# A change to a kernel

A Trainium2 kernel in raw Bass. Each change is traced through the code before it is run; then its result is given, and at the end why.

## The inputs

From the reference program:

~~~python
D_MODEL = 1024
BATCH = 1
SEQ = 1024
DEPTH = 2
DEC_BATCH = 8
DEC_SEQ = 4
PAST_LEN = 2048
PAGE_SIZE = 128
HEAD_DIM = 128
SB_HEADS = 12
BRANCH_WIDTH = 1536
MEM_HEADS = 4
MEM_WIDTH = 512
MIX_WIDTH = 2048
MEM_LEN = 256
POOL_WINDOWS = (2, 4, 8, 16)
POOL_GROUPS = 4
POOL_GROUP_WIDTH = 384
POOL_STATE_LEN = 15
POOL_IN_WIDTH = 4096
SB_IN_WIDTH = 7168
SB_BIAS_INIT = -7.0
Q_BLOCK = 128
RMS_EPS = 1e-6
N_POOL_LAYERS = (DEPTH + 1) // 2
N_SB_LAYERS = DEPTH // 2
kernel_name = "hybrid_pool_stickbreak_memory_decode_step"
_drawn_inputs = setup_inputs
def setup_inputs(seed: int = 0) -> dict:
    key = jax.random.key(seed)
    ks = jax.random.split(key, 21)
    f32 = jnp.float32
    n_pages = PAST_LEN // PAGE_SIZE
    n_used = DEC_BATCH * n_pages
    n_phys = n_used + n_used // 4
    def nrm(k, shape, scale=1.0):
        return jax.random.normal(k, shape, f32) * scale
    page_table = jax.random.permutation(ks[7], n_phys)[:n_used].reshape(DEC_BATCH, n_pages).astype(jnp.int32)
    return {
        "x_prompt": nrm(ks[0], (BATCH, SEQ, D_MODEL)),
        "x_sample": nrm(ks[1], (DEC_BATCH, DEC_SEQ, D_MODEL)),
        "cache_mem_k": nrm(ks[2], (DEPTH, DEC_BATCH, MEM_LEN, MEM_HEADS, HEAD_DIM)),
        "cache_mem_v": nrm(ks[3], (DEPTH, DEC_BATCH, MEM_LEN, MEM_HEADS, HEAD_DIM)),
        "state_pool": nrm(ks[4], (N_POOL_LAYERS, DEC_BATCH, POOL_STATE_LEN, BRANCH_WIDTH)),
        "cache_sb_k": nrm(ks[5], (N_SB_LAYERS, n_phys, PAGE_SIZE, SB_HEADS, HEAD_DIM)),
        "cache_sb_v": nrm(ks[6], (N_SB_LAYERS, n_phys, PAGE_SIZE, SB_HEADS, HEAD_DIM)),
        "page_table": page_table,
        "mem_prompt": nrm(ks[8], (BATCH, MEM_LEN, D_MODEL)),
        "norm_g": 1.0 + nrm(ks[9], (DEPTH, D_MODEL), 0.05),
        "w_in_pool": nrm(ks[10], (N_POOL_LAYERS, D_MODEL, POOL_IN_WIDTH), D_MODEL ** -0.5),
        "w_pool_grp": nrm(ks[11], (N_POOL_LAYERS, POOL_GROUPS, POOL_GROUP_WIDTH, POOL_GROUP_WIDTH), POOL_GROUP_WIDTH ** -0.5),
        "pool_scale": 1.0 + nrm(ks[12], (N_POOL_LAYERS, BRANCH_WIDTH), 0.05),
        "w_in_sb": nrm(ks[13], (N_SB_LAYERS, D_MODEL, SB_IN_WIDTH), D_MODEL ** -0.5),
        "sb_bias": SB_BIAS_INIT + nrm(ks[19], (N_SB_LAYERS, SB_HEADS), 0.3),
        "mem_norm_g": 1.0 + nrm(ks[14], (DEPTH, D_MODEL), 0.05),
        "w_mem_kv": nrm(ks[15], (DEPTH, D_MODEL, 2 * MEM_WIDTH), D_MODEL ** -0.5),
        "mem_q_g": 1.0 + nrm(ks[16], (DEPTH, HEAD_DIM), 0.05),
        "mem_k_g": 1.0 + nrm(ks[17], (DEPTH, HEAD_DIM), 0.05),
        "w_out": nrm(ks[18], (DEPTH, MIX_WIDTH, D_MODEL), MIX_WIDTH ** -0.5),
    }
def setup_inputs(seed=0):
    import zlib
    import numpy as np
    out = dict(_drawn_inputs(seed))
    spreads = {}
    factors = {'cache_sb_k': 3.065, 'pool_scale': 2.769, 'sb_bias': 8.0, 'mem_q_g': 8.0}
    for name, (base, spread) in spreads.items():
        noise = np.random.default_rng([zlib.crc32(name.encode()), seed]).standard_normal(out[name].shape)
        drawn = base * np.exp(spread * noise) if base else spread * noise
        out[name] = __import__('jax').numpy.asarray(drawn.astype(out[name].dtype))
    for name, factor in factors.items():
        out[name] = (out[name] * factor).astype(out[name].dtype)
    return out
~~~

## The kernel

This version passes the check below. Parts that the changes do not touch are left out, as marked.

~~~python
from contextlib import ExitStack
import concourse.bass as bass
from concourse import mybir
F32 = mybir.dt.float32
F32R = mybir.dt.float32r
I32 = mybir.dt.int32
ALU = mybir.AluOpType
ACT = mybir.ActivationFunctionType
AX_X = mybir.AxisListType.X
P = 128
D = 1024
KD = D // P
SEQ = 1024
NB_S, T_S = 8, 4
# ... lines 15 to 18 left out
TILES = SEQ // P
# ... lines 20 to 36 left out
class Kit:
# ... lines 38 to 45 left out
    def sem(self, name):
        handle = self.nc.alloc_semaphore(name=self.tag + name)
        self.sems.append(handle)
        return handle
# ... lines 50 to 67 left out
def setup_phase(nc, c, A):
    with ExitStack() as ctx:
# ... lines 70 to 76 left out
        loaded, made, turned, kept, steps = (k.sem(n) for n in ("loaded", "made", "turned", "kept", "steps"))
# ... lines 78 to 97 left out
                                 base=0, pattern=[[-1, P]], channel_multiplier=1).then_inc(made, 1)
                gp.affine_select(out=c["before"][:, :], in_=c["ones"][:, :], compare_op=ALU.is_gt, fill=0.0,
                                 base=0, pattern=[[1, P]], channel_multiplier=-1).then_inc(made, 1)
                gp.affine_select(out=c["neg"][:, :], in_=c["neg"][:, :], compare_op=ALU.is_gt, fill=NEG,
                                 base=0, pattern=[[1, P]], channel_multiplier=-1).then_inc(made, 1)
                keep = c["keep_new"][:, :].rearrange("p (b t) -> p b t", t=T_S)
                gp.affine_select(out=keep, in_=c["ones"][0:SAMPLES, 0:SAMPLES].rearrange("p (b t) -> p b t", t=T_S),
                                 compare_op=ALU.is_ge, fill=0.0, base=0, pattern=[[-T_S, NB_S], [0, T_S]],
                                 channel_multiplier=1).then_inc(steps, 1)
                gp.wait_ge(steps, 5)
                gp.affine_select(out=keep, in_=keep, compare_op=ALU.is_gt, fill=0.0, base=0,
                                 pattern=[[T_S, NB_S], [1, T_S]], channel_multiplier=-1).then_inc(made, 1)
            @block.tensor
            def _(pe):
                pe.wait_ge(made, 5)
                pe.wait_ge(loaded, 96)
                pe.transpose(bank[0][:, 0:NV], rows[0:NV, :], c["ident"][0:NV, 0:NV])
                pe.matmul(bank[1][:, 0:2 * HD + HEADS], c["ones"][0:1, :], row0[:, :], start=True,
                          stop=True).then_inc(turned, 1)
            @block.vector
            def _(dve):
                dve.wait_ge(steps, 3)
                dve.tensor_copy(posf[:, :], pos[:, :]).then_inc(kept, 1)
                dve.wait_ge(kept, 1)
                dve.reciprocal(rec[:, :], posf[:, :]).then_inc(kept, 1)
                dve.wait_ge(kept, 2)
                for g, w in enumerate(WINDOWS):
                    dve.tensor_scalar(c["short"][:, g, :], rec[:, :], float(w), 1.0, ALU.mult, ALU.max).then_inc(kept, 1)
                dve.wait_ge(turned, 1)
                dve.tensor_copy(c["vec"][:, :], bank[0][:, 0:NV]).then_inc(kept, 1)
                dve.tensor_copy(c["rowb"][:, :], bank[1][:, 0:2 * HD + HEADS]).then_inc(kept, 1)
                dve.wait_ge(made, 5)
                dve.tensor_scalar(c["neg_new"][:, :], c["keep_new"][:, :], 1.0, -NEG, ALU.subtract,
                                  ALU.mult).then_inc(kept, 1)
def norm_phase(nc, c, A, hT_hi, hT_lo, source, i):
    with ExitStack() as ctx:
        k = Kit(nc, ctx, f"n{i}_")
        grow = k.sb("grow", [P, D])
        x = k.sb("x", [P, TILES + 1, D])
        xn = k.sb("xn", [P, 2, D])
        junk = k.sb("junk", [P, D])
        ss = k.sb("ss", [P, 4 * (TILES + 1)])
        bank = k.ps("bank", 4)
        loaded = [k.sem(f"loaded{i}") for i in range(TILES + 1)]
        squared, mean, root, inv, normed, turned, hi, lo = (
            k.sem(n) for n in ("squared", "mean", "root", "inv", "normed", "turned", "hi", "lo"))
        gained = k.sem("gained")
        four = lambda t: t.rearrange("p (k m) -> p k m", k=4)
        N = TILES + 1
        col = lambda what, t: ss[:, what * N + t:what * N + t + 1]
        tok = lambda t: t * P if t < TILES else LAST
        with nc.Block() as block:
            @block.sync
            def _(sp):
                for t in range(N):
                    if t == 4:
                        load_ahead(sp, c, 0, A["w_in_sb"][0][:, 0:KU])
                    if t == 1:
                        sp.dma_start(grow[:, :], A["norm_g"][i].partition_broadcast(P)).then_inc(gained, 16)
                    pieces = source(t)
                    for r0, r1, src in pieces:
                        sp.dma_start(x[r0:r1, t, :], src).then_inc(loaded[t], 32 // len(pieces))
            @block.scalar
            def _(act):
                def evacuate(t):
                    for q in range(2):
                        act.wait_ge(turned, 2 * t + q + 1)
                        if t == N - 1 and q == 0:
                            act.wait_ge(lo, 2 * t)
                        act.activation(hT_hi[:, 4 * q:4 * q + 4, tok(t):tok(t) + P], four(bank[2 * (t % 2) + q][:, :]),
                                       ACT.Copy).then_inc(hi, 1)
                for t in range(N):
                    act.wait_ge(loaded[t], 32)
                    if t >= 1:
                        act.wait_ge(squared, t)
                    act.activation(junk[:, :], x[:, t, :], ACT.Square, accum_out=col(0, t)).then_inc(squared, 1)
                    act.wait_ge(mean, t + 1)
                    act.activation(col(2, t), col(1, t), ACT.Sqrt).then_inc(root, 1)
                    if t >= 1:
                        evacuate(t - 1)
                    if t == 3:
                        high_ahead(act, c, 0, KU)
                evacuate(N - 1)
            @block.vector
            def _(dve):
                def rest(t):
                    for q in range(2):
                        dve.wait_ge(hi, 2 * t + q + 1)
                        dve.tensor_tensor(hT_lo[:, 4 * q:4 * q + 4, tok(t):tok(t) + P], four(bank[2 * (t % 2) + q][:, :]),
                                          hT_hi[:, 4 * q:4 * q + 4, tok(t):tok(t) + P].bitcast(F32),
                                          ALU.subtract).then_inc(lo, 1)
                for t in range(N):
                    dve.wait_ge(squared, t + 1)
                    dve.tensor_scalar(col(1, t), col(0, t), 1.0 / D, EPS, ALU.mult, ALU.add).then_inc(mean, 1)
                    dve.wait_ge(root, t + 1)
                    dve.reciprocal(col(3, t), col(2, t)).then_inc(inv, 1)
                    dve.wait_ge(inv, t + 1)
                    if t >= 2:
                        dve.wait_ge(turned, 2 * t - 2)
                    if t == 0:
                        dve.wait_ge(gained, 16)
                    dve.scalar_tensor_tensor(out=xn[:, t % 2, :], in0=x[:, t, :], scalar=col(3, t), in1=grow[:, :],
                                             op0=ALU.mult, op1=ALU.mult).then_inc(normed, 1)
                    if t >= 1:
                        rest(t - 1)
                    if t == 3:
                        low_ahead(dve, c, 0, KU)
                rest(N - 1)
            @block.tensor
            def _(pe):
                for t in range(N):
                    pe.wait_ge(normed, t + 1)
                    if t >= 2:
                        pe.wait_ge(lo, 2 * (t - 1))
                    for kk in range(KD):
                        ins = pe.transpose(bank[2 * (t % 2) + kk // 4][:, (kk % 4) * P:(kk % 4 + 1) * P],
                                           xn[:, t % 2, kk * P:(kk + 1) * P], c["ident"][:, :])
                        if kk % 4 == 3:
                            ins.then_inc(turned, 1)
def front_phase(nc, c, A, O, S, hT_hi, hT_lo, source):
    with ExitStack() as ctx:
        k = Kit(nc, ctx, "f_")
        NX, WC = 3, 2 * P
        x = k.sb("x", [P, NX, D])
# ... lines 222 to 224 left out
        ss = k.sb("ss", [P, 4 * (TILES + 1)])
# ... lines 226 to 240 left out
        xl = [k.sem(f"xl{n}") for n in range(NX)]
        wl = [k.sem(f"wl{n}") for n in range(2)]
        s = {n: k.sem(n) for n in (
            "gl squared mean root inv normed turned hi lo ml msq mmean mroot minv mnormed mturned mkept whi wlo thi tlo "
            "made ksq kmean kroot kinv kout kturned ktev vout stored").split()}
        N = TILES + 1
        col = lambda what, t: ss[:, what * N + t:what * N + t + 1]
        tok = lambda t: t * P if t < TILES else LAST
        four = lambda t: t.rearrange("p (k m) -> p k m", k=4)
        after = {1: [("A", 0)], 2: [("W", 0)], 3: [("W", 1), ("T", 0)], 4: [("P", 0), ("W", 2), ("P", 1)],
                 5: [("K", 0), ("P", 2), ("W", 3)], 6: [("P", 3), ("W", 4), ("V", 0)],
                 7: [("W", 5), ("T", 1), ("P", 4), ("P", 5), ("W", 6)],
                 8: [("K", 1), ("P", 6), ("W", 7), ("X", 0), ("P", 7), ("V", 1)]}
        with nc.Block() as block:
# ... lines 255 to 305 left out
            def _(act):
# ... lines 307 to 351 left out
                for t in range(N):
# ... lines 353 to 366 left out
                    for what, n in after.get(t, ()):
# ... lines 368 to 370 left out
                        elif what != "P":
                            {"A": memory_norm, "W": weights, "T": memory_turned, "K": key_norm, "V": values}[what](n)
            @block.vector
            def _(dve):
# ... lines 375 to 423 left out
                for t in range(N):
# ... lines 425 to 439 left out
                    for what, n in after.get(t, ()):
                        if what == "X":
                            low_ahead(dve, c, 0, KU)
                        elif what not in "PV":
                            {"A": memory_norm, "W": weights, "T": memory_turned, "K": key_norm}[what](n)
            @block.tensor
            def _(pe):
# ... lines 447 to 456 left out
                def product(q):
                    i, n, half = q // 4, q % 4 // 2, q % 2
# ... lines 459 to 461 left out
                    for j in range(MJ):
                        if half == 0 and n == 1:
                            pe.wait_ge(s["kout"], MJ * i + j + 1)
                        if half == 0 and n == 0 and i:
                            pe.wait_ge(s["vout"], j + 1)
                        for kk in range(KD):
                            ins = product3(pe, mb[j][:, half * WC:(half + 1) * WC], mT_hi[:, kk, j * P:(j + 1) * P],
# ... lines 469 to 492 left out
                for t in range(N):
                    turn(t)
                    for what, n in after.get(t, ()):
                        if what in "APK":
                            {"A": memory_norm, "P": product, "K": key_norm}[what](n)
def pool_phase(nc, c, A, O, S, hT_hi, hT_lo):
    with ExitStack() as ctx:
# ... lines 500 to 506 left out
        up = k.sb("up", [P, GB, EXT])
# ... lines 508 to 516 left out
        wl = [k.sem(f"wl{i}") for i in range(2)]
        names = ("whi wlo wgl uready uevac stl zeroed sturned pooled mixed mready sums tailt tailc stored "
                 "ystored carried").split()
        s = {n: k.sem(n) for n in names}
# ... lines 521 to 531 left out
        with nc.Block() as block:
# ... lines 533 to 659 left out
            def _(pe):
# ... lines 661 to 670 left out
                for g in range(GROUPS):
                    for half in range(2):
                        pe.wait_ge(s["wlo"] if g + half else c["ahead_lo"], 2 * g + half if g + half else 1)
                        for m in range(GB):
                            blk = 3 * half + m
                            for n in range(NT):
# ... lines 677 to 680 left out
                                for kk in range(KD):
                                    ins = product3(pe, bank[(blk % 2) * 3 + n][:, 0:TT],
                                                   w_hi[half][:, kk, m * P:(m + 1) * P], w_lo[half][:, kk, m * P:(m + 1) * P],
# ... lines 684 to 706 left out
def memory_attention_phase(nc, c, A, O, S, yT, i, w_src, q0, g0, hT_hi, hT_lo, hctx, following):
    with ExitStack() as ctx:
# ... lines 709 to 720 left out
        NC = TILES * MH + 1
        bank = k.ps("bank", 8)
        wl = [k.sem(f"wl{n}") for n in range(2)]
        kl = [k.sem(f"kl{n}") for n in range(3)]
        names = "ktr own whi wlo ready evac squares padded sqready".split()
        s = {n: k.sem(n) for n in names}
# ... lines 727 to 822 left out
        vl = [k.sem(f"vl{n}") for n in range(BL)]
        names = ("msq mean root inv rs kev ksc score mxs nbs ex rec nrm nrmP "
                 "kevD tr ptA ptD pv ym smx snb sex srec snrm str_ spt spv sve sel sym stored").split()
        s.update({n: k.sem(n) for n in names})
# ... lines 827 to 832 left out
        with nc.Block() as block:
            @block.sync
            def _(sp):
# ... lines 836 to 849 left out
                sp.wait_ge(s["ym"], TILES - 1)
# ... lines 851 to 853 left out
                sp.wait_ge(s["ym"], TILES)
# ... lines 855 to 857 left out
            def _(act):
# ... lines 859 to 879 left out
                for t in range(TILES):
                    turned_probs(act, t)
                    if t + 2 < TILES:
# ... lines 883 to 893 left out
            def _(dve):
# ... lines 895 to 912 left out
                def maxima(t):
                    for half in range(2):
                        dve.wait_ge(s["score"], 2 * t + half + 1)
                        ins = dve.reduce_max(mx[:, t % 2, 2 * half:2 * half + 2],
                                             bank[2 * (t % 2) + half][:, :].rearrange("p (h m) -> p h m", h=2), AX_X)
# ... lines 918 to 943 left out
                for t in range(TILES):
# ... lines 945 to 949 left out
                    if t + 1 < TILES:
                        weights(t + 1)
                    if t + 2 < TILES:
                        maxima(t + 2)
                    if t == TILES - 1:
# ... lines 955 to 960 left out
            def _(gp):
                for t in range(TILES):
# ... lines 963 to 967 left out
            def _(pe):
                pe.wait_ge(s["sqready"], BG * MH)
                for t in range(TILES):
# ... lines 971 to 1039 left out
                for t in range(TILES):
# ... lines 1041 to 1058 left out
                    if t + 2 < TILES:
# ... lines 1060 to 1069 left out
                    if t == TILES - 2:
# ... lines 1071 to 1082 left out
class OutAhead:
    def __init__(self, nc, ctx, c, A, S, i, arena):
        self.k, self.c, self.A, self.S, self.i, self.arena = Kit(nc, ctx, f"of{i}_", "right"), c, A, S, i, arena
        self.order = list(range(KM)) if i == 0 else list(range(10)) + [12, 13, 14, 15, 10, 11]
        self.early, self.late = [([(0, 4), (4, 8), (8, 12)], (12, 16)), ([(0, 5), (5, 10), (12, 16)], (10, 12))][i]
    def allocate(self):
# ... lines 1089 to 1097 left out
        self.wl = [k.sem(f"wl{n}") for n in range(RAW)]
        self.samples = arena.samples
        self.whi, self.wlo, self.yl, self.yhi, self.ylo, self.sl, self.gated = (
            k.sem(n) for n in ("whi", "wlo", "yl", "yhi", "ylo", "sl", "gated"))
    def weights(self, sp, at):
        j = self.order[at]
        sp.dma_start(self.w[at % RAW], self.A["w_out"][self.i, j * P:(j + 1) * P, :]).then_inc(self.wl[at % RAW], 16)
    def rows(self, sp, r, signal):
        sp.dma_start(self.y[:, r[0]:r[1], :], self.S[f"yT{self.i}"][r[0]:r[1], :, 0:P].rearrange("k p t -> p k t")
                     ).then_inc(signal, 16)
    def sample_rows(self, sp, a, b):
        sp.dma_start(self.samples[:, a:b, :], self.S[f"yT{self.i}"][a:b, :, SEQ:T].rearrange("k p t -> p k t")
                     ).then_inc(self.sl, 16)
    def fetch(self, sp):
        for at in range(SPLIT):
            self.weights(sp, at)
        self.sample_rows(sp, 0, HEADS)
        for r in self.early:
            self.rows(sp, r, self.yl)
        for at in range(SPLIT, RAW):
            self.weights(sp, at)
    def fetch_part(self, sp, n):
        if n < SPLIT:
            self.weights(sp, n)
        elif n < SPLIT + len(self.early):
            self.rows(sp, self.early[n - SPLIT], self.yl)
            if n == SPLIT:
                self.sample_rows(sp, HEADS, KM)
        else:
            for at in range(SPLIT, RAW):
                self.weights(sp, at)
    def high(self, act, t):
        n = t - 2
        if 0 <= n < SPLIT:
            act.wait_ge(self.wl[n], 16)
            act.activation(self.w_hi[n][:, :], self.w[n], ACT.Copy).then_inc(self.whi, 1)
        if SPLIT <= n < SPLIT + len(self.early):
            act.wait_ge(self.yl, 16 * len(self.early))
            a, b = self.early[n - SPLIT]
            act.activation(self.y_hi[:, a:b, :], self.y[:, a:b, :], ACT.Copy).then_inc(self.yhi, 1)
    def low(self, dve, t):
        n = t - 2
        if 0 <= n < SPLIT:
            dve.wait_ge(self.whi, n + 1)
            dve.tensor_tensor(self.w_lo[n][:, :], self.w[n], self.w_hi[n][:, :].bitcast(F32), ALU.subtract
                              ).then_inc(self.wlo, 1)
        if SPLIT <= n < SPLIT + len(self.early):
            dve.wait_ge(self.yhi, n - SPLIT + 1)
            a, b = self.early[n - SPLIT]
            dve.tensor_tensor(self.y_lo[:, a:b, :], self.y[:, a:b, :], self.y_hi[:, a:b, :].bitcast(F32), ALU.subtract
                              ).then_inc(self.ylo, 1)
def out_phase(nc, c, A, yT, i, source, target, sample_in, sample_out, begun):
    with ExitStack() as ctx:
        k = Kit(nc, ctx, f"o{i}_")
        w, wl, y = begun.w, begun.wl, begun.y
        w_hi = begun.w_hi + [k.sb(f"w_hi{n}", [P, D], F32R) for n in range(SPLIT, KM)]
        w_lo = begun.w_lo + [k.sb(f"w_lo{n}", [P, D], F32R) for n in range(SPLIT, KM)]
        y_hi = [begun.y_hi, k.sb("y_hi1", [P, KM, P], F32R)]
        y_lo = [begun.y_lo, k.sb("y_lo1", [P, KM, P], F32R)]
        x = k.sb("x", [P, 2, D])
        CT = P // SAMPLES
        DC = D // CT
        xs = k.sb("xs", [P, DC])
        bank = k.ps("bank", 4)
        sbank = k.ps("sbank")
        xl = [k.sem(f"xl{n}") for n in range(2)]
        ol = [k.sem(f"ol{n}") for n in range(2)]
        s = {n: k.sem(n) for n in "yl yhi ylo ready added xsl made sadded stored".split()}
        N = TILES
        tok = lambda t: t * P
        part_of = lambda t: slice(0, KM) if t else slice(*begun.late)
        with nc.Block() as block:
            @block.sync
            def _(sp):
                def load_x(t):
                    if t >= 2:
                        sp.wait_ge(ol[t % 2], 16 * (t // 2))
                    sp.dma_start(x[:, t % 2, :], source(t)).then_inc(xl[t % 2], 16)
                def load_y(t):
                    sp.wait_ge(s["ylo"], t)
                    sp.dma_start(y[:, :, :], yT[:, :, tok(t):tok(t) + P].rearrange("k p t -> p k t")).then_inc(s["yl"], 16)
                    load_x(t)
                begun.rows(sp, begun.late, s["yl"])
                if i == 0:
                    begun.sample_rows(sp, HEADS, KM)
                for at in range(RAW, KM):
                    sp.wait_ge(begun.wlo, at - RAW + 1)
                    sp.wait_ge(s["made"], at - RAW + 1)
                    begun.weights(sp, at)
                    if at == 2 * RAW:
                        load_y(1)
                load_x(0)
                for m in range(CT):
                    sp.dma_start(xs[m * SAMPLES:(m + 1) * SAMPLES, :], sample_in[:, m * DC:(m + 1) * DC]
                                 ).then_inc(s["xsl"], 16)
                for t in range(N):
                    sp.wait_ge(s["added"], 2 * t + 2)
                    sp.dma_start(target(t), x[:, t % 2, :]).then_inc(ol[t % 2], 16)
                    if t + 2 < N:
                        load_y(t + 2)
                    if t == 1:
                        sp.wait_ge(s["sadded"], 1)
                        for m in range(CT):
                            sp.dma_start(sample_out[:, m * DC:(m + 1) * DC], xs[m * SAMPLES:(m + 1) * SAMPLES, :]
                                         ).then_inc(s["stored"], 16)
                sp.wait_ge(s["stored"], 16 * CT)
                for n in range(2):
                    sp.wait_ge(ol[n], 16 * ((N - n + 1) // 2))
            @block.scalar
            def _(act):
                def part(t):
                    act.wait_ge(s["yl"], 16 * (t + 1))
                    if t >= 2:
                        act.wait_ge(s["ready"], 2 * (t - 1))
                    r = part_of(t)
                    act.activation(y_hi[t % 2][:, r, :], y[:, r, :], ACT.Copy).then_inc(s["yhi"], 1)
                for at in range(SPLIT, KM):
                    if at == RAW:
                        part(0)
                    if at == KM - 3:
                        part(1)
                    act.wait_ge(wl[at % RAW], 16 * (at // RAW + 1))
                    act.activation(w_hi[at][:, :], w[at % RAW], ACT.Copy).then_inc(begun.whi, 1)
                for t in range(2, N):
                    part(t)
            @block.vector
            def _(dve):
                def rest(t):
                    dve.wait_ge(s["yhi"], t + 1)
                    r = part_of(t)
                    dve.tensor_tensor(y_lo[t % 2][:, r, :], y[:, r, :], y_hi[t % 2][:, r, :].bitcast(F32),
                                      ALU.subtract).then_inc(s["ylo"], 1)
                for at in range(SPLIT, KM):
                    if at == RAW:
                        rest(0)
                    if at == KM - 3:
                        rest(1)
                    dve.wait_ge(begun.whi, at + 1)
                    dve.tensor_tensor(w_lo[at][:, :], w[at % RAW], w_hi[at][:, :].bitcast(F32), ALU.subtract
                                      ).then_inc(begun.wlo, 1)
                for t in range(N):
                    if t and t + 1 < N:
                        rest(t + 1)
                    if t == 1:
                        dve.wait_ge(s["xsl"], 16 * CT)
                        dve.wait_ge(s["made"], KM)
                        dve.tensor_tensor(xs[:, :], sbank[:, 0:DC], xs[:, :], ALU.add).then_inc(s["sadded"], 1)
                    dve.wait_ge(xl[t % 2], 16 * (t // 2 + 1))
                    for half in range(2):
                        dve.wait_ge(s["ready"], 2 * t + half + 1)
                        a = x[:, t % 2, half * 512:(half + 1) * 512]
                        dve.tensor_tensor(a, bank[2 * (t % 2) + half][:, :], a, ALU.add).then_inc(s["added"], 1)
            @block.tensor
            def _(pe):
                def sample_product(at):
                    kk = begun.order[at]
                    if i == 0:
                        pe.wait_ge(begun.sl, 16 if kk < HEADS else 32)
                    elif kk < HEADS:
                        pe.wait_ge(begun.gated, 1)
                    else:
                        pe.wait_ge(begun.sl, 16)
                    pe.wait_ge(wl[at % RAW], 16 * (at // RAW + 1))
                    for m in range(CT):
                        ins = pe.matmul(sbank[m * SAMPLES:(m + 1) * SAMPLES, 0:DC], begun.samples[:, kk, :],
                                        w[at % RAW][:, m * DC:(m + 1) * DC], start=at == 0, stop=at == KM - 1)
                    ins.then_inc(s["made"], 1)
                for t in range(N):
# ... lines 1266 to 1271 left out
                    for at, kk in enumerate(begun.order):
# ... lines 1273 to 1278 left out
                        for half in range(2):
                            n = slice(half * 512, (half + 1) * 512)
                            ins = product3(pe, bank[2 * (t % 2) + half][:, :], y_hi[t % 2][:, kk, :],
# ... lines 1282 to 1285 left out
def in_phase(nc, c, A, O, S, hT_hi, hT_lo):
    with ExitStack() as ctx:
# ... lines 1288 to 1292 left out
        krows = k.sb("krows", [P, 2, TILES, P])
# ... lines 1294 to 1298 left out
        wl = [k.sem(f"wl{n}") for n in range(2)]
        sl = [k.sem(f"sl{n}") for n in range(2)]
        kl = [k.sem(f"kl{n}") for n in range(2)]
        vl = [k.sem(f"vl{n}") for n in range(VR)]
        s = {n: k.sem(n) for n in "whi wlo ready evac turned rowed vready vevac".split()}
# ... lines 1304 to 1310 left out
        N = TILES + 1
        tok = lambda t: t * P if t < TILES else LAST
# ... lines 1313 to 1322 left out
        with nc.Block() as block:
# ... lines 1324 to 1343 left out
            def _(gp):
                for u in range(VU):
# ... lines 1346 to 1348 left out
                    if t < TILES:
# ... lines 1350 to 1463 left out
class StickAhead:
    def __init__(self, nc, ctx, c, A, O, S, arena, out):
        self.arena, self.out = arena, out
        self.k, self.c, self.A, self.O, self.S = Kit(nc, ctx, "bf_", "right"), c, A, O, S
    def allocate(self):
# ... lines 1469 to 1479 left out
        self.kl = [k.sem(f"kl{n}") for n in range(NK)]
        self.vl = [k.sem(f"vl{n}") for n in range(NV)]
        self.paged, self.scored, self.rest, self.queried, self.added = (
            k.sem(n) for n in ("paged", "scored", "rest", "queried", "added"))
    def allocate_rest(self, k):
        self.vpage += [k.sb(f"vpage{n}", [P, BW]) for n in range(NV - 2, NV)]
        self.gh = k.sb("gh", [P, 2, SEQ])
        self.vh = k.sb("vh", [P, 2, TILES, HD])
# ... lines 1488 to 1504 left out
        A, S = self.A, self.S
# ... lines 1506 to 1511 left out
        sp.wait_ge(self.paged, 16)
        for n in range(NK):
            self.keys(sp, n)
        for n in range(NV - 2):
            self.values(sp, n)
    def fetch_rest(self, sp):
        O, S = self.O, self.S
        sp.dma_start(self.vh[:, 0, :, :], O["sbv_p"][0, 0, :, 0, :].rearrange("(t p) d -> p t d", p=P)
                     ).then_inc(self.rest, 16)
        sp.dma_start(self.gh[:, 0, :], S["gT"][0, :, 0:SEQ]).then_inc(self.rest, 16)
        sp.dma_start(self.kn[:, :, :], S["kT"][:, :, SEQ:T].rearrange("h p t -> p h t")).then_inc(self.added, 16)
        sp.dma_start(self.qn[:, :, :], S["qT"][:, :, SEQ:T].rearrange("h p t -> p h t")).then_inc(self.added, 16)
        sp.dma_start(self.vn[:, :], O["sbv_s"][0].rearrange("b t h d -> (b t) (h d)")).then_inc(self.added, 16)
    def high(self, act, t):
        pass
    def low(self, dve, t):
        pass
def stick_phase(nc, c, A, O, S, begun):
    Q = P // PG
    QW = PG * T_S
    GC = HEADS * QW
    BC = 2 * GC
    UR = HH * QW
    CT = 32
    QP = PG * CT + QW
    TP = 8
    VT, VM = P // CT, HEADS // (P // CT)
    VR = P
    VC = VM * HD
    NU = 8 * NB_S
    NBLK = NU // 4
    LAG = 7
    NC_ = HEADS * SAMPLES
    steps = []
    for h in range(HEADS):
        for ch in range(2):
            for kb in range(4 * ch + 3, -1, -1):
                first_q = max(kb * P, ch * 512)
                steps.append((h, ch, kb, first_q, (ch + 1) * 512 - first_q, kb >= 4 * ch, kb == 4 * ch + 3, kb == 0))
    NSTEP = len(steps)
    PH = NSTEP // HEADS
    SLOTS = NU + LAG + 1
    ENDS = list(range(LAG)) + list(range(NU, SLOTS))
    middle = NSTEP - len(ENDS)
    share = [0] * SLOTS
    for k in range(SLOTS):
        m = k - LAG
        share[k] = 1 if k in ENDS else (m + 1) * middle // (NU - LAG) - m * middle // (NU - LAG)
    assert sum(share) == NSTEP and min(share) >= 1
    order = []
    slot_of = []
    def prompt_step(k):
        p = len(slot_of)
        slot_of.append((k, p - sum(share[0:k])))
        order.append(("P", p))
    for k in range(SLOTS):
        for half in range(2):
            if half == 0 or share[k] == 2:
                prompt_step(k)
            if k < NU:
                order.append(("K", k, half))
            elif half == 0:
                order.append(("O", k - NU))
            if half == 0:
                if 1 <= k <= NU:
                    order.append(("T", k - 1))
                if k % 4 == 0 and 4 <= k <= NU:
                    order.append(("D", k // 4 - 1))
                if k % 4 == 2 and 6 <= k:
                    order.append(("C", (k - 6) // 4)) if (k - 6) // 4 < NBLK else None
                if k < 4:
                    order.append(("N", k))
                if k >= LAG + 8 and (k - LAG) % 8 == 0:
                    order.append(("S", (k - LAG) // 8 - 1))
            elif k % 4 == 0 and 4 <= k <= NU:
                order.append(("E", k // 4 - 1))
            if share[k] == 3:
                prompt_step(k)
            n = 2 * (k - LAG) + half
            if 0 <= n < 8 * NBLK:
                if n % PAGES == 1:
                    order.append(("V", n - 1))
                if n % PAGES:
                    order.append(("V", n))
    with ExitStack() as ctx:
        k = Kit(nc, ctx, "b_")
        begun.allocate_rest(k)
        qh, kh, vh, gh, kpage, kt, vpage, qs = (begun.qh, begun.kh, begun.vh, begun.gh, begun.kpage, begun.kt, begun.vpage,
                                                begun.qs)
        out = begun.out
        out.allocate()
        gs = out.samples[:, 0:HEADS, :]
        z = k.sb("z", [P, 3, 512])
        soft = k.sb("soft", [P, 2, 512])
        spl = k.sb("spl", [P, 512])
        spl_hi = k.sb("spl_hi", [P, 3, 512], F32R)
        spl_lo = k.sb("spl_lo", [P, 3, 512], F32R)
        suffix_r = k.sb("suffix_r", [P, P], F32R)
        before_r = k.sb("before_r", [P, P], F32R)
        ident_r = k.sb("ident_r", [P, P], F32R)
        neg_r = k.sb("neg_r", [P, P], F32R)
        a = k.sb("a", [P, 3, 512])
        qd = k.sb("qd", [P, 2, HEADS * QP])
        kev = k.sb("kev", [UR, 4, P])
        vev = k.sb("vev", [VR, VC])
        onew = k.sb("onew", [P, HEADS, SAMPLES])
        dz = k.sb("dz", [P, 2, BC])
        dx = k.sb("dx", [P, BC])
        dsp = k.sb("dsp", [P, 2, BC])
        dr = k.sb("dr", [P, 2, BC])
        daw = k.sb("daw", [P, PAGES, VR])
        bias = k.sb("bias", [P, BC])
        nsp = k.sb("nsp", [P, HEADS, SAMPLES])
        zbank = k.ps("zbank", 2)
        cbank = k.ps("cbank")
        obank = k.ps("obank")
        sbank = k.ps("sbank", 2)
        krow = k.ps("krow")
        vout = k.ps("vout")
        s = {n: k.sem(n) for n in (
# ... lines 1632 to 1634 left out
        hl = [k.sem(f"hl{n}") for n in range(2)]
        gl = [k.sem(f"gl{n}") for n in range(2)]
        wl = [k.sem(f"wl{n}") for n in range(2)]
        ys = [k.sem(f"ys{n}") for n in range(2)]
# ... lines 1639 to 1645 left out
        with nc.Block() as block:
            @block.sync
            def _(sp):
                begun.fetch_rest(sp)
                sp.dma_start(gs, S["gT"][:, :, SEQ:T].rearrange("h p t -> p h t")).then_inc(s["gsl"], 16)
                for e in order:
                    if e[0] == "K" and e[1] % 2 != e[2]:
                        for x in (2 * (e[1] % 2), 2 * (e[1] % 2) + 1):
                            n = PG * (e[1] // 2) + x
                            if n + NK < PG * NU // 2:
                                sp.wait_ge(s["ktr"], PG * (e[1] // 2 * 2 + 1) + x + 1)
                                begun.keys(sp, n + NK)
                    if e[0] == "K" and e[2] == 0:
# ... lines 1659 to 1667 left out
                    if e[0] == "O" and e[1] <= SPLIT + len(out.early):
                        if e[1] == 0:
                            sp.wait_ge(s["ktr"], PG * NU)
# ... lines 1671 to 1674 left out
            def _(gp):
# ... lines 1676 to 1698 left out
                def queries(i):
                    if i >= 2:
                        gp.wait_ge(s["kr"], 8 * (i - 1))
                    for half in range(2):
                        place = qd[:, i % 2, half * HH * QP:(half + 1) * HH * QP].rearrange("p (h w) -> p h w", w=QP)
                        place = place[:, :, 0:PG * CT].rearrange("p h (f c) -> p h f c", c=CT)
                        for x in range(PG):
                            r = slice(x * Q, (x + 1) * Q)
                            src = qs[r, half * HH * PG:(half + 1) * HH * PG, i * T_S:(i + 1) * T_S]
                            gp.tensor_copy(place[r, :, :, x * T_S:(x + 1) * T_S],
                                           src.rearrange("p (h f) t -> p h f t", f=PG)).then_inc(s["qb"], 1)
                            gp.wait_ge(s["qb"], 2 * PG * i + PG * half + x + 1)
# ... lines 1711 to 1735 left out
                for e in order:
# ... lines 1737 to 1742 left out
                    if e[0] == "K" and e[1] % 8 == 1 and e[2] == 1 and 2 <= e[1] // 8 + 1 < NB_S:
# ... lines 1744 to 1750 left out
            def _(act):
# ... lines 1752 to 1819 left out
                for e in order:
                    if e[0] == "P":
                        step(e[1])
                    if e[0] == "O" and e[1] >= 3:
                        act.wait_ge(s["kr"], NU)
# ... lines 1825 to 1833 left out
                    if e[0] == "K" and e[2] == 1:
# ... lines 1835 to 1843 left out
            def _(dve):
# ... lines 1845 to 1877 left out
                def step(t):
# ... lines 1879 to 1884 left out
                    for x in pieces[0]:
                        if u < NU:
# ... lines 1887 to 1890 left out
                    for x in pieces[1]:
                        if u < NU:
# ... lines 1893 to 1981 left out
                for e in order:
# ... lines 1983 to 1996 left out
                    if e[0] == "O" and e[1] >= 3:
                        dve.wait_ge(s["kr"], NU)
# ... lines 1999 to 2005 left out
            def _(pe):
# ... lines 2007 to 2051 left out
                def unit(u, odd):
                    i, half = u // 8, u % 2
                    if odd == 0:
                        pe.wait_ge(s["ktr"], PG * (u + 1))
                        pe.wait_ge(s["qb"], 2 * PG * i + PG * (half + 1))
                        if u:
                            pe.wait_ge(s["rev"], u)
                    for f in range(PG):
                        for pair in range(HH // 2):
                            h = 2 * pair + odd
                            at = (half * HH + h) * QP - odd * QW + f * CT
# ... lines 2063 to 2067 left out
                def turned(u):
                    b = u // 4
                    g, half = group(u)
# ... lines 2071 to 2076 left out
                    place = sbank[b % 2][:, (g % 2) * GC:(g % 2 + 1) * GC].rearrange(
                        "p (m x n t) -> p n m x t", m=VM, x=PG, n=VT)[:, half * VT // 2:(half + 1) * VT // 2]
# ... lines 2079 to 2102 left out
                                        vpage[n % NV][:, m * VC:(m + 1) * VC], start=n % PAGES == 0,
                                        stop=n % PAGES == PAGES - 1)
                    ins.then_inc(s["vdone"], 1)
                def select(i):
                    pe.wait_ge(s["ve"], i + 1)
                    own = vout[:, 0:HEADS * T_S].rearrange("p (n m t) -> p n m t", n=VT, t=T_S)
                    pick = c["ident"][:, :].rearrange("p (n c) -> p n c", n=VT)
                    for m in range(VM):
                        ins = pe.matmul(own[:, :, m, :], vev[:, m * HD:(m + 1) * HD], pick[:, :, m * TP:m * TP + T_S],
                                        start=True, stop=True)
                    ins.then_inc(s["sel"], 1)
                def new_tokens(m):
                    if m == 0:
                        pe.wait_ge(begun.added, 48)
                        for h in range(HEADS):
                            ins = pe.matmul(sbank[1][0:SAMPLES, h * SAMPLES:(h + 1) * SAMPLES], kn[:, h, :], qn[:, h, :],
                                            start=True, stop=True)
                        ins.then_inc(s["nz"], 1)
                    if m == 2:
                        pe.wait_ge(s["nm"], 1 + HEADS)
                        pe.matmul(sbank[1][0:SAMPLES, 0:NC_], c["suffix"][0:SAMPLES, 0:SAMPLES],
                                  nsp[0:SAMPLES, :, :].rearrange("p h t -> p (h t)"), start=True, stop=True
                                  ).then_inc(s["nz"], 1)
                    if m == 3:
                        pe.wait_ge(s["na"], 1)
                        for h in range(HEADS):
                            ins = pe.matmul(vout[:, h * SAMPLES:(h + 1) * SAMPLES], vn[:, h * HD:(h + 1) * HD], an[:, h, :],
                                            start=True, stop=True)
                        ins.then_inc(s["nz"], 1)
                for t in range(3):
                    scores(t)
                for e in order:
                    if e[0] == "P":
                        step(e[1])
                    if e[0] == "K":
                        unit(e[1], e[2])
                    if e[0] == "T":
                        turned(e[1])
                    if e[0] == "C":
                        sums(e[1])
                    if e[0] == "V":
                        page(e[1])
                    if e[0] == "S":
                        select(e[1])
                    if e[0] == "N":
                        new_tokens(e[1])
                    if e == ("P", NSTEP - 1):
                        values(NSTEP - 1)
def program(nc, A, O):
    S = {n: nc.dram_tensor(f"scratch_{n}", shape, F32, kind="Internal").ap() for n, shape in (
        ("yT0", (16, P, T)), ("yT1", (16, P, T)), ("x1", (T, D)), ("qT", (HEADS, P, T)), ("kT", (HEADS, P, T)),
        ("gT", (HEADS, P, T)), ("mkT", (2, P, MH * MEM)))}
    with ExitStack() as ctx:
        k = Kit(nc, ctx, "c_")
        c = {"ident": k.sb("ident", [P, P]), "ones": k.sb("ones", [P, P]), "suffix": k.sb("suffix", [P, P]),
             "before": k.sb("before", [P, P]), "neg": k.sb("neg", [P, P]),
             "keep_new": k.sb("keep_new", [SAMPLES, SAMPLES]), "neg_new": k.sb("neg_new", [SAMPLES, SAMPLES]),
             "short": k.sb("short", [P, GROUPS, 16]), "vec": k.sb("vec", [P, 46]),
             "rowb": k.sb("rowb", [P, 2 * HD + HEADS])}
        setup_phase(nc, c, A)
        def x_rows(t):
            if t < TILES:
                return [(0, P, A["x_prompt"][0, t * P:(t + 1) * P, :])]
            return [(0, P - SAMPLES, A["x_prompt"][0, LAST:SEQ, :]),
                    (P - SAMPLES, P, A["x_sample"].rearrange("b t d -> (b t) d"))]
        def x1_rows(t):
            return [(0, P, S["x1"][t * P:(t + 1) * P, :])] if t < TILES else [(0, P, S["x1"][LAST:T, :])]
        flat = lambda a: a.rearrange("b t d -> (b t) d")
        tile = lambda t: slice(t * P, (t + 1) * P)
        ends = ((lambda t: A["x_prompt"][0, tile(t), :], lambda t: S["x1"][tile(t), :], flat(A["x_sample"]), S["x1"][SEQ:T, :]),
                (lambda t: S["x1"][tile(t), :], lambda t: O["y_prompt"][0, tile(t), :], S["x1"][SEQ:T, :], flat(O["y_sample"])))
        for i in range(2):
            with ExitStack() as lctx:
                c["w"] = Kit(nc, lctx, f"l{i}_", "right").sb("w", [P, KD, KU])
                arena = Arena(nc, lctx, c, i)
                out = OutAhead(nc, lctx, c, A, S, i, arena)
                sctx = lctx.enter_context(ExitStack())
                with ExitStack() as hctx:
                    kh = Kit(nc, hctx, f"h{i}_", "right")
                    hT_hi = kh.sb("hT_hi", [P, KD, T], F32R)
                    hT_lo = kh.sb("hT_lo", [P, KD, T], F32R)
                    c["w_hi"], c["w_lo"] = (kh.sb(n, [P, KD, KU], F32R) for n in ("w_hi", "w_lo"))
                    c["ahead_loaded"], c["ahead_hi"], c["ahead_lo"] = (
                        kh.sem(n) for n in ("ahead_loaded", "ahead_hi", "ahead_lo"))
                    if i == 0:
                        front_phase(nc, c, A, O, S, hT_hi, hT_lo, x_rows)
                        pool_phase(nc, c, A, O, {"yT": S["yT0"]}, hT_hi, hT_lo)
                        w_in, q0, following = A["w_in_pool"][0], 2 * BW, out
                    else:
                        norm_phase(nc, c, A, hT_hi, hT_lo, x1_rows, i)
                        in_phase(nc, c, A, O, S, hT_hi, hT_lo)
                        w_in, q0, following = A["w_in_sb"][0], 4 * BW, StickAhead(nc, sctx, c, A, O, S, arena, out)
                    with ExitStack() as mctx:
                        km = Kit(nc, mctx, f"mem{i}_")
                        c["mkT"], c["mv"] = km.sb("mkT", [P, MH, MEM]), km.sb("mv", [P, MJ, MW])
                        memory_attention_phase(nc, c, A, O, S, S[f"yT{i}"], i, w_in, q0, q0 + MW, hT_hi, hT_lo, hctx,
                                               following)
                if i:
                    stick_phase(nc, c, A, O, S, following)
                sctx.close()
                out_phase(nc, c, A, S[f"yT{i}"], i, *ends[i], out)
_INS = ["x_prompt", "x_sample", "cache_mem_k", "cache_mem_v", "state_pool", "cache_sb_k", "cache_sb_v", "page_table",
        "mem_prompt", "norm_g", "w_in_pool", "w_pool_grp", "pool_scale", "w_in_sb", "sb_bias", "mem_norm_g", "w_mem_kv",
        "mem_q_g", "mem_k_g", "w_out"]
_OUTS = [("y_prompt", (1, SEQ, D)), ("y_sample", (NB_S, T_S, D)),
         ("mem_k", (2, 1, MEM, MH, HD)), ("mem_v", (2, 1, MEM, MH, HD)),
         ("pool_p", (1, 1, HIST, BW)), ("pool_s", (1, NB_S, HIST, BW)),
         ("sbk_p", (1, 1, SEQ, HEADS, HD)), ("sbv_p", (1, 1, SEQ, HEADS, HD)),
         ("sbk_s", (1, NB_S, T_S, HEADS, HD)), ("sbv_s", (1, NB_S, T_S, HEADS, HD))]
def kernel(**inputs):
    import numpy as _np
    import concourse.bacc as _bacc
    from concourse import mybir as _mybir
    from concourse.bass_utils import run_bass_kernel_spmd as _run
    nc = _bacc.Bacc("TRN2", target_bir_lowering=False, num_devices=1)
    arrays, A, O = {}, {}, {}
    for name in _INS:
        a = _np.ascontiguousarray(inputs[name])
# ... lines 2221 to 2227 left out
~~~

## The check

Each version is built for the chip and then run in the instruction-level simulator with its race detector on. The run must end, and the outputs must be finite and agree with the reference within bounds. A version can fail by a data race, a semaphore race, a deadlock, NaN or inf, wrong values, a read of memory that it has not written, or a refusal by the build. The simulator fills memory that was never written with NaN and refuses most reads of bytes that still belong to an earlier tile. The race detector takes semaphore waits and drains, with what follows from them, as order. Queue order serves between TensorE's matmuls and transposes, except in the row-tile case below; on another engine it does not order a compute instruction's write after an earlier compute instruction's read, whatever the distance. It also counts as data races, when nothing orders them, two engines on one PSUM bank and 32-partition quadrant, reads included; two matmuls from different row tiles of one tiling mode into one bank and quadrant; and two Pool instructions in which different Q7 cores both read or both write the same 16 partitions, the cores being counted from each operand's start partition. A wait on an engine's compute instruction covers its earlier compute instructions. Most reads of SBUF or PSUM bytes last written under another tensor's name are refused, padding included.

## Change 1, to the kernel above

~~~diff
--- before.py
+++ after.py
@@ -154,12 +154,18 @@
                         load_ahead(sp, c, 0, A["w_in_sb"][0][:, 0:KU])
                     if t == 1:
                         sp.dma_start(grow[:, :], A["norm_g"][i].partition_broadcast(P)).then_inc(gained, 16)
+                    if t == TILES - 1:
+                        for n in range(2):
+                            sp.wait_ge(c["ol"][0][n], 16 * TILES // 2)
                     pieces = source(t)
                     for r0, r1, src in pieces:
                         sp.dma_start(x[r0:r1, t, :], src).then_inc(loaded[t], 32 // len(pieces))
             @block.scalar
             def _(act):
                 def evacuate(t):
+                    if t == 0:
+                        for n in range(2):
+                            act.wait_ge(c["ol"][0][n], 16 * TILES // 2)
                     for q in range(2):
                         act.wait_ge(turned, 2 * t + q + 1)
                         if t == N - 1 and q == 0:
@@ -1161,7 +1167,7 @@
         bank = k.ps("bank", 4)
         sbank = k.ps("sbank")
         xl = [k.sem(f"xl{n}") for n in range(2)]
-        ol = [k.sem(f"ol{n}") for n in range(2)]
+        ol = c["ol"][i]
         s = {n: k.sem(n) for n in "yl yhi ylo ready added xsl made sadded stored".split()}
         N = TILES
         tok = lambda t: t * P
@@ -1201,8 +1207,9 @@
                             sp.dma_start(sample_out[:, m * DC:(m + 1) * DC], xs[m * SAMPLES:(m + 1) * SAMPLES, :]
                                          ).then_inc(s["stored"], 16)
                 sp.wait_ge(s["stored"], 16 * CT)
-                for n in range(2):
-                    sp.wait_ge(ol[n], 16 * ((N - n + 1) // 2))
+                if i:
+                    for n in range(2):
+                        sp.wait_ge(ol[n], 16 * ((N - n + 1) // 2))
             @block.scalar
             def _(act):
                 def part(t):
@@ -2159,6 +2166,7 @@
              "keep_new": k.sb("keep_new", [SAMPLES, SAMPLES]), "neg_new": k.sb("neg_new", [SAMPLES, SAMPLES]),
              "short": k.sb("short", [P, GROUPS, 16]), "vec": k.sb("vec", [P, 46]),
              "rowb": k.sb("rowb", [P, 2 * HD + HEADS])}
+        c["ol"] = [[k.sem(f"ol{i}{n}") for n in range(2)] for i in range(2)]
         setup_phase(nc, c, A)
         def x_rows(t):
             if t < TILES:
~~~

### Trace

**Step 1. The hunks.**
- norm_phase, sync queue: at `t == TILES - 1` two new waits on `c["ol"][0][n]` for `16 * TILES // 2`.
- norm_phase, ScalarE: the same two waits at the head of `evacuate(0)`, before the first write of `hT_hi`.
- out_phase: `ol` becomes `c["ol"][i]` in place of two semaphores of the phase's own Kit.
- out_phase, end of the sync queue: the final waits on `ol` now run only for `i` equal to 1.
- program: four semaphores, `ol00`, `ol01`, `ol10`, `ol11`, made by the Kit tagged `c_`.

The memory involved is the DRAM scratch `x1`, the out_phase tile `x` that the stores read, and whatever norm_phase places over it.

**Step 2. The semaphore counts.** `sp.dma_start(target(t), x[:, t % 2, :]).then_inc(ol[t % 2], 16)` runs for t = 0..7. Tiles 0, 2, 4, 6 raise `ol[0]` to 64, and tiles 1, 3, 5, 7 raise `ol[1]` to 64. `16 * TILES // 2` is 128 // 2 = 64, so the new waits ask for the full total and can be met. In layer 1, out_phase uses `c["ol"][1]`, which starts unused, and its waits `16 * ((N - n + 1) // 2)` give 16*4 = 64 for n = 0 and 16*(8//2) = 64 for n = 1. No count carries over between layers. The values are reachable, so the waits themselves do not hang.

**Step 3. Lifetime and order of definition.** `c["ol"]` is filled before `setup_phase`, inside the `c_` Kit, which stays open through both layers. norm_phase is called only with i = 1, after out_phase(0) has issued all eight stores. The names `c_ol00` to `c_ol11` are distinct. What a Kit does with its semaphores on exit is in left-out lines; the `c_` Kit does not exit between the phases.

**Step 4. What the removed wait covered.** In layer 0 the removed wait showed that stores 0..7 to `S["x1"]` had landed and had finished reading `x`. Which of them does the sync queue still wait for inside out_phase(0)? `load_x(t)` holds `sp.wait_ge(ol[t % 2], 16 * (t // 2))` for t >= 2. By hand:
- t = 0: store 0, then load_y(2), whose load_x(2) waits `ol[0]` >= 16: store 0 landed.
- t = 1: store 1, then load_x(3) waits `ol[1]` >= 16: store 1 landed.
- t = 4: store 4, then load_x(6) waits `ol[0]` >= 48: stores 0, 2, 4 landed.
- t = 5: store 5, then load_x(7) waits `ol[1]` >= 48: stores 1, 3, 5 landed.
- t = 6: store 6; `t + 2 < N` is 8 < 8, false, so no load and no wait.
- t = 7: store 7, likewise no wait.

After the loop comes `sp.wait_ge(s["stored"], 16 * CT)`, which concerns only the sample rows `S["x1"][SEQ:T, :]`. So on leaving out_phase(0), stores 6 and 7 are issued but not known to be complete.

**Step 5. What norm_phase reads, and when.** The source is `x1_rows`: for t < 8 it is `S["x1"][t*P:(t+1)*P, :]`, for t = 8 it is `S["x1"][LAST:T, :]`. The sync loop in order:
- t = 0: reads rows 0..127, written by store 0, already waited for on this queue.
- t = 1: `grow` load, then rows 128..255, store 1, covered.
- t = 4: `load_ahead`, then rows 512..639, store 4, covered by `ol[0]` >= 48.
- t = 5: rows 640..767, store 5, covered by `ol[1]` >= 48.
- t = 6: rows 768..895, written by store 6. The new condition is `t == TILES - 1`, that is t == 7, so no wait has run yet.
- t = 7: waits both semaphores to 64, then reads rows 896..1023, covered.
- t = 8: the rows from LAST on, covered by the same waits and, for the sample rows, by `stored`.

The load at t = 6 therefore has nothing between it and store 6.

**Step 6. Does something else order store 6 before load 6?** Both are issued from the sync queue. The Trainium skill's DMA page states that two DMAs through the same engine or queue are not ordered for a read after a write, and that the reader must follow a wait on the writer's completion semaphore. `ol[0]` reaching 64 marks store 6 complete, and the sync queue waits for that only at t = 7. The ScalarE wait in `evacuate(0)` orders ScalarE, not the sync queue: no instruction of norm_phase's sync loop waits on anything ScalarE increments in that phase's printed lines. `loaded[6]` is raised by the load itself and says nothing about its source. The end of the `nc.Block()` can make engines meet, but the sequencer's issue of a DMA is not its completion; the passing code's explicit closing waits on `ol` and `stored` supplied that. The pair stays open: a DRAM write of rows 768..895 and a read of the same rows, unordered.

**Step 7. The SBUF side of the two outstanding stores.** Could norm_phase overwrite out_phase's `x` while stores 6 and 7 read it? Left allocations before `x` in out_phase are 8*(16 - SPLIT) KiB of weights plus 16 KiB of `y_hi1` and `y_lo1`; SPLIT is in left-out lines. norm_phase's left tiles are 4 + 36 + 8 + 4 KiB and a small `ss`, about 52 KiB, so there is no overlap unless SPLIT exceeds 11. On the right, `hT_hi` is written after the ScalarE waits, and `hT_lo` follows through `hi`; `high_ahead` comes at t = 3, after `evacuate(0)` at t = 1. `c["w"]` is first on the right in both layers with one shape, so it held live data beside `x` in layer 0 too. No second fault shows here.

**Step 8. Weighing.** The counts, lifetimes and SBUF reuse hold as far as printed. The fault is the placement of the sync wait: it guards tiles 7 and 8, while tile 6, the other outstanding store, is read one trip earlier. The conflict needs no special schedule, since no semaphore path joins the two accesses. The forecast is a data race reported on the DRAM scratch `x1`, rows 768 to 895, between the out_phase(0) store of tile 6 and the norm_phase load of tile 6; stale or NaN values would be only a consequence.

Verdict before the run: it fails with a data race (chance of passing: 7 in 100).

### Result

The version failed with a data race.

~~~text
RaceCondition: Single-core race (core 0)
READ(scratch_x1) without proper synchronization with prior op WRITE(scratch_x1) that updates c_ol00 to 64, but this READ only waited on c_ol00 >= 48. Both are SDMA packets (numbered per (queue, engine) ring, over the whole run, in the order their producers registered them): prior is packets on HWDGE queue of SP (qSPDynamicHW) engines 0,1,2,3,4,5,6,7,8,9,10,11,12,13,14,15 (#147 on engine 0); current is packets on HWDGE queue of SP (qSPDynamicHW) engines 0,1,2,3,4,5,6,7,8,9,10,11,12,13,14,15 (#157 on engine 0): same ring (engine 0), but no packet from #147 up to (not including) #157 carries DMB, [cut]
Prior Instruction I-5396 :  SP DMACopy wait:S[o0_added]>=14 out=[dt.float32@scratch_x1_set+786432:[[1024, 128], [1, 1024]]] in=[dt.float32@o0_x_set:[[2048, 128], [1, 1024]]] queue=qSPDynamicHW mode=Copy oob_is_err=True cce_op=AluOpType.bypass single_packet=False ant_dge_precooked=True  update:S[c_ol00]+=16
Current Instruction I-6492 :  SP DMACopy out=[dt.float32@n1_x_set+6144:[[9216, 128], [1, 1024]]] in=[dt.float32@scratch_x1_set+786432:[[1024, 128], [1, 1024]]] queue=qSPDynamicHW mode=Copy oob_is_err=True cce_op=AluOpType.bypass single_packet=False ant_dge_precooked=True  update:S[n1_loaded6]+=32
~~~

## Trying a fix

Steps 5 and 6 found this: offset 786432 is 6*128*1024, row 768 of `scratch_x1`; I-5396 is store 6, raising `c_ol00` to 64, and I-6492 is the `n1_loaded6` load, ordered only by `c_ol00` >= 48. The wait must precede load 6. The message is cut.

~~~diff
--- before.py
+++ after.py
@@ -155,5 +155,5 @@
                     if t == 1:
                         sp.dma_start(grow[:, :], A["norm_g"][i].partition_broadcast(P)).then_inc(gained, 16)
-                    if t == TILES - 1:
+                    if t == TILES - 2:
                         for n in range(2):
                             sp.wait_ge(c["ol"][0][n], 16 * TILES // 2)
~~~

At t = 6 the sync queue now waits for both semaphores to reach 64 before load 6, so the loads of tiles 6, 7 and 8 follow all eight stores; earlier tiles keep the waits from `load_x`. Both totals are reachable from stores already issued, so no deadlock follows. The remaining risk is a hidden SBUF overlap between `o0_x` and a layer 1 tile whose placement rests on left-out lines; the printed sizes and the ScalarE waits make that unlikely. Chance of passing: 91 in 100.

The patched version passed the check.

The run confirms that the wait at `t == TILES - 2` ends the race; the patched version was not run on a chip. It cures the fault and keeps the waits moved out of out_phase. Load 6 needs only `ol[0]`, yet it now also waits for store 7 through `ol[1]`, so that overlap of one trip is given up. ScalarE's waits were not tested alone. No other printed place needs mending.

## Why change 1 failed

The deciding rule is in the Trainium skill's DMA page: a DMA that reads what an earlier DMA wrote must be issued after a wait on the first one's completion semaphore, since a shared queue or engine does not order them. Before the change, the unconditional closing waits of out_phase supplied this for the last two stores. A chip could therefore read stale `x1` rows too (not run).

The trace in hindsight. The forecast was right, and by the real cause. Steps 4 to 6 decided it, and they hold. Step 7 rested on the left-out `SPLIT`; its 52 KiB and its limit of 11 recount correctly. The failing run said nothing of SBUF reuse, but the patched version passed with stores 6 and 7 still open on entry to norm_phase, so the check found no second fault there, as step 7 expected. Step 3 left Kit's exit open; no run tested that alone.

To carry over. When a phase's closing DMA wait is moved into a later phase, list the stores still unawaited at the exit, and check that a wait for each comes before the first access that conflicts with it: a load of the rows that it writes, another write to those rows, or a write over the tile that it reads. The wait may stand on the queue that issues that access, or reach it through another semaphore.
